# A change to a kernel

A Trainium2 kernel in raw Bass. Each change is traced through the code before it is run; then its result is given, and at the end why.

## The inputs

From the reference program:

~~~python
D_MODEL = 1024
BATCH = 1
SEQ = 1024
DEPTH = 1
N_MIXERS = 2
N_HGRN_LAYERS = (DEPTH + N_MIXERS - 1) // N_MIXERS
N_ATTN_LAYERS = (DEPTH - 1 + N_MIXERS - 1) // N_MIXERS
HGRN_HEAD_DIM = 128
HGRN_HEADS = D_MODEL // HGRN_HEAD_DIM
HGRN_CHUNK = 64
ATTN_HEADS = 16
ATTN_HEAD_DIM = D_MODEL // ATTN_HEADS
DILATED_GROUPS = ((128, 1), (512, 4), (2048, 16))
N_GROUPS = len(DILATED_GROUPS)
ATTN_BLOCK = 128
MLP_HIDDEN = 4 * D_MODEL
NORM_EPS = 1e-6
MIX_WIDTH = D_MODEL
CONV_WIDTH = MIX_WIDTH // 2
CONV_GROUPS = 8
CONV_K = 3
RET_WIDTH = MIX_WIDTH - CONV_WIDTH
RET_HEADS = 4
RET_HEAD_DIM = RET_WIDTH // RET_HEADS
RET_CHUNK = 128
ROPE_BASE = 10000.0
D_FF = 4 * D_MODEL
IN_COLS = 3 * CONV_WIDTH + 4 * RET_WIDTH
_drawn_inputs = setup_inputs
def setup_inputs(seed=0):
    out = dict(first_inputs(seed))
    for name, value in second_inputs(seed + 1).items():
        if name != "x":
            out[name + "_2"] = value
    return out
def setup_inputs(seed=0):
    import zlib
    import numpy as np
    out = dict(_drawn_inputs(seed))
    spreads = {}
    factors = {'hgrn_out_norm': 3.254, 'ret_norm_g_2': 3.215, 'norm_mlp': 2.721, 'conv_norm_g_2': 2.883}
    for name, (base, spread) in spreads.items():
        noise = np.random.default_rng([zlib.crc32(name.encode()), seed]).standard_normal(out[name].shape)
        drawn = base * np.exp(spread * noise) if base else spread * noise
        out[name] = __import__('jax').numpy.asarray(drawn.astype(out[name].dtype))
    for name, factor in factors.items():
        out[name] = (out[name] * factor).astype(out[name].dtype)
    return out
~~~

## The kernel

This version passes the check below. Parts that the changes do not touch are left out, as marked.

~~~python
from contextlib import ExitStack
from dataclasses import dataclass
import numpy as np
import concourse.bass as bass
from concourse import mybir
ALU = mybir.AluOpType
ACT = mybir.ActivationFunctionType
F32 = mybir.dt.float32
F32R = mybir.dt.float32r
U8 = mybir.dt.uint8
P = 128
D = 1024
S = 1024
KT = D // P
HALF = 512
NH = S // HALF
BLK = 128
NB = S // BLK
# ... lines 19 to 24 left out
HEADS1 = D // P
# ... lines 26 to 28 left out
LEVELS = 8
PLAIN_DOWN = (4 + 8 * GROUPS[0] + 4, 4 + 8 * GROUPS[1])
MLP_UNITS = (PLAIN_DOWN[0] + KT, PLAIN_DOWN[1] + PAIRS)
B11, T1, B21, B22, T3, T2, T4 = range(7)
# ... lines 33 to 53 left out
U_PAIRED1 = U_IN1 + 6
# ... lines 55 to 97 left out
    for first, end in ((U_PAIRED1, U_G1), (U_PAIRED, U_OUT2)):
# ... lines 99 to 102 left out
    first = pair_start(u)
# ... lines 104 to 117 left out
T_NORM4 = T_NORM3 + 2
# ... lines 119 to 127 left out
        first = T_HGRN if n == 1 else T_HGRN2 + len(HG_ORDER) * (n - 2)
# ... lines 129 to 131 left out
    at = RET_ORDER.index(name)
# ... lines 133 to 144 left out
    n, stride, first = step
# ... lines 146 to 148 left out
def earlier_uses(step, back=0):
    if isinstance(step, int):
        return (step + back) // 2
    n, stride, first = step
# ... lines 153 to 155 left out
def build(nc, stream, x_t, gains, conv_w, lower_bound, head_rows, head_scalars, rope, ident_in, ones_in, masks_in, x_park, op_park, end1_park, out_t):
    with ExitStack() as ctx:
# ... lines 158 to 168 left out
        def sem(name):
            return ctx.enter_context(nc.semaphore(name))
        KB = 1024
        at_x, at_r0, at_r1 = room(32 * KB), room(88 * KB), room(64 * KB)
        x_res = place("x_res", [P, KT, S], at=at_x)
        x_in = place("x_in", [P, KT, S], at=at_x)
        x_in_at = (2, 3, 4, 5, 0, 1, 6, 7)
# ... lines 176 to 189 left out
        work = place("work", [P, 4, HALF], at=at_work)
# ... lines 191 to 193 left out
        sig = place("sig", [P, NH, HALF], at=at_sig)
# ... lines 195 to 198 left out
        gain = place("gain", [P, 9, KT])
        lb = place("lb", [P, 5, KT])
        cw = place("cw", [P, 3, CONV_TILES])
        tok_rms = place("tok_rms", [P, 2, NB, 2])
        G_MIX1, G_MLP1, G_MIX2, G_MLP2, G_FINAL, G_OUT1, G_OUT2, G_END1, G_END1_MIX2 = range(9)
# ... lines 204 to 208 left out
        def h_part(b, query, half=None):
            first, pairs = (0, NB // 2) if half is None else (half * HALF, NB // 4)
            even, odd = (S, -S) if query else (0, S)
            return bass.AP(tensor=h_kq[b], offset=even + first,
                           ap=[[2 * S, P], [2 * BLK, pairs], [BLK + odd, 2], [1, BLK]])
        def h_block(b, query, c):
            return h_kq[b][:, (c + query) % 2, c * BLK:(c + 1) * BLK]
        def by_chunk(x):
            return x.rearrange("p (j o t) -> p j o t", o=2, t=BLK)
# ... lines 218 to 245 left out
        for op, m, half in ((B11, 4, 0), (T1, 4, 1), (B21, 6, 0), (B22, 6, 1)):
# ... lines 247 to 284 left out
        for op, m, half in ((B11, 0, 0), (B21, 2, 0), (B22, 2, 1)):
# ... lines 286 to 298 left out
        for op, m, half in ((B11, 0, 0), (T4, 0, 1), (B21, 2, 0), (B22, 2, 1)):
# ... lines 300 to 309 left out
        side_ps = ctx.enter_context(nc.psum_tensor("side_ps", [P, 2, S], F32))
# ... lines 311 to 323 left out
        side_done = sem("side_done")
# ... lines 325 to 380 left out
        final_tile = sem("final_tile")
        gained = sem("gained")
        rms_copied = sem("rms_copied")
        last_turned = sem("last_turned")
        chunk_final = sem("chunk_final")
        pool_final = sem("pool_final")
# ... lines 387 to 408 left out
        in1 = PairedStage(U_PAIRED1, IN1_PAIRS, PAIR_BANKS1, PAIR_FREED1, -1, sem("in1_prod"), sem("in1_copied"),
                          sem("in1_used"), sem("in1_sum"), sem("in1_high"), sem("in1_parts"), sem("in1_up_high"),
# ... lines 411 to 446 left out
        QUARTER = HALF // 2
# ... lines 448 to 452 left out
        NORM_CHUNKS = [range(0, 4), range(4, 6), range(6, 8)]
        NORM_TOKENS = [slice(0, HALF), slice(HALF, HALF + QUARTER), slice(HALF + QUARTER, S)]
# ... lines 455 to 460 left out
        def last_home_was(n):
# ... lines 462 to 464 left out
            if n >= WHOLE_PIECES + 2:
                first = 0
# ... lines 467 to 473 stand in the diff
        @block.sync
        def _(sp):
# ... lines 476 to 486 left out
            def load_x(half, k):
                tok = slice(half * HALF, (half + 1) * HALF)
                sp.dma_start(x_in[:, x_in_at[k], tok], x_t[k, :, tok]).then_inc(x_landed[half][k], 16)
# ... lines 490 to 494 left out
            sp.dma_start(lb[:, 0], lower_bound).then_inc(params_in, 16)
# ... lines 496 to 505 left out
            sp.wait_ge(side_done, hgrn_step(HEADS1 + 1, "back") + 1)
# ... lines 507 to 515 left out
            def mlp(u_before, u0, index):
# ... lines 517 to 532 left out
                def group(g):
                    def load(u):
                        load_next(at(g, 8, u0 + u), u % 2)
                    load(6)
                    load(7)
                    fetch_behind(g, 2, 4, 0)
                    fetch_behind(g, 2, 4, 1)
                    load(8)
                    fetch_behind(g, 2, 4, 2)
                    load(9)
                    load(10)
                    swap(g, 0)
                    fetch_op(g, 0)
                    swap(g, 1)
                    load(11)
                    fetch_op(g, 1)
                    load(12)
                    swap(g, 2)
                    fetch_op(g, 2)
                    load(13)
# ... lines 553 to 573 left out
            for k in range(KT):
# ... lines 575 to 577 left out
                sp.dma_start(x_res[:, k], x_t[k]).then_inc(x_again[k], 16)
# ... lines 579 to 597 left out
            for k in range(KT):
                sp.dma_start(x_res[:, k], end1_park[k // 2, :, k % 2]).then_inc(x_again[k], 16)
# ... lines 600 to 602 left out
            def store(k, part):
                tok = NORM_TOKENS[part]
                sp.dma_start(out_t[k, :, tok], x_res[:, k, tok]).then_inc(stored, 16)
            def store_two(k, part):
                tok, ks = NORM_TOKENS[part], slice(k, k + 2)
                sp.dma_start(out_t[ks, :, tok].rearrange("k p t -> p k t"), x_res[:, ks, tok]).then_inc(stored, 16)
            for n in range(KT // 2):
                sp.wait_ge(final_tile, n + 1)
# ... lines 611 to 628 stand in the diff
        def _(pool):
            def split_unit(u, slot, slot_free=None):
                pool.wait_ge(w_landed[slot], (u - slot) * 8 + 16)
                if slot_free is not None:
                    pool.wait_ge(*slot_free)
                elif not (isinstance(u, int) and u < 2):
# ... lines 635 to 724 left out
            def split_paired(s, j):
                u = s.first + 2 * j
                raw, s12_raw = w_raw[:, 0], s12[0]
# ... lines 728 to 777 left out
            def split_mlp(u0, index):
# ... lines 779 to 781 left out
                def group(g, q):
                    split_both(at(g, 8, u0 + 4), at(g, GROUP_PAIRS, q + 3))
                    for p in range(PAIRS):
                        split_pair(at(g, 8, u0 + 6 + p), p % 2, at(g, GROUP_PAIRS, q + 5 + p))
                    in_turn(at(g, 8, u0 + 10), at(g, GROUP_PAIRS, q + 9))
# ... lines 787 to 837 left out
            split_mlp(U_MLP2, 1)
            pool.wait_ge(rms_copied, 1)
# ... lines 840 to 850 stand in the diff
                if half == 0:
                    pe.wait_ge(w_split, u + 1)
                if not (isinstance(u, int) and u < 2):
                    pe.wait_ge(evac, u * 2 + (half - 3))
            def tiles(slot, half, region, ks, count=None, into=None):
                into = prod_ps[:, 2 * slot + half] if into is None else into
# ... lines 857 to 899 left out
            def blocks_128(pair, lhs, rhs, n=NB):
# ... lines 901 to 903 left out
                mm.then_inc(side_done, 1)
            def turn(pair, src, n=NB):
                for c in range(n):
                    mm = nc.tensor.transpose(side_ps[:, pair, c * BLK:(c + 1) * BLK], src(c), ident[:])
                mm.then_inc(side_done, 1)
# ... lines 909 to 947 left out
            def hgrn_steps(n, par):
# ... lines 949 to 952 left out
                def level(number, h, b):
                    if number == 0:
                        pe.wait_ge(qk_ready, h + 1)
                        pair = pair_free(step("L0"))
                        blocks_128(pair, lambda c: h_block(b, False, c), lambda c: h_block(b, True, c))
                        return
                    pe.wait_ge(level_mixed, h * (LEVELS - 1) + number)
                    pair = pair_free(step(f"L{number}"))
                    size = (1 << number) // 2
                    for j in range(NB // 2):
                        moving = bass.AP(tensor=h_kq[b], offset=(2 * j + 1) * BLK,
                                         ap=[[2 * S, P], [S - BLK + size, 2], [2 * size, BLK // (2 * size)],
                                             [1, size]])
                        mm = nc.tensor.matmul(side_ps[:, pair, j * BLK:(j + 1) * BLK], h_mix[:, j], moving,
                                              start=True, stop=True)
                    mm.then_inc(side_done, 1)
                def newer_level(number):
                    if newer:
                        level(number, n - 1, prev)
# ... lines 972 to 1060 left out
            def paired(s, j, after):
# ... lines 1062 to 1066 left out
                def copied(n):
# ... lines 1068 to 1219 left out
            def end_piece_sums(n):
                pe.wait_ge(sq_ready, 81 + n)
                sums = last_sums(work[:, 2 * ((n + 1) % 2)], NORM_TOKENS[2].start, False, n == len(LAST_ORDER) - 1)
                if n == len(LAST_ORDER) - 1:
                    sums.then_inc(side_done, 1)
# ... lines 1225 to 1229 left out
            def end_spread(part):
# ... lines 1231 to 1241 left out
                mm.then_inc(side_done, 1)
            def last_down(u, h_count):
# ... lines 1244 to 1281 left out
                whole(first + 6)
                end_spread(1)
# ... lines 1284 to 1290 stand in the diff
                end_spread(2)
            def mlp(u0, index, before, h_before, t_norm, count, roots):
# ... lines 1293 to 1307 left out
                def fourth(g, p):
# ... lines 1309 to 1311 left out
                    wino(bank_a[p % 2], p % 2, A22, h_op[T4], False).then_inc(down_prod, 1)
                def pairs(g):
                    for p in range(PAIRS):
# ... lines 1315 to 1322 left out
                        wino(bank_b, slot, S1, h_op[T1], True).then_inc(down_prod, 1)
# ... lines 1324 to 1331 left out
                        wino(bank_a[p % 2], slot, S2, h_op[T2], False).then_inc(down_prod, 1)
# ... lines 1333 to 1345 left out
                        wino(bank_a[p % 2], slot, S3, h_op[T3], False).then_inc(prod, 2)
# ... lines 1347 to 1362 left out
                def copied(g, r, n):
# ... lines 1364 to 1442 left out
                def group(g):
                    up_pair(g, 2, 3, 4, near_banks, in_last=lambda: first(g, 0))
                    pairs(g)
                    up_pair(g, 3, 9, 10, far_banks, both_split=False, behind_down=True, fetched=True)
# ... lines 1447 to 1560 left out
        def _(dve):
            def tokens(half):
                return slice(half * HALF, (half + 1) * HALF)
# ... lines 1564 to 1567 left out
            def done_step(step):
                dve.wait_ge(side_done, step_number(step) + 1)
# ... lines 1570 to 1575 left out
                dve.drain()
                nc.vector.reciprocal(one_norm[:, chunks], one_norm[:, chunks]).then_inc(var_ready, 1)
            def take_norm(t):
# ... lines 1579 to 1584 stand in the diff
                    wait_prod(u, half)
                    return bank(slot, half), evac
                j, odd = divmod(u - s.first, 2)
# ... lines 1588 to 1591 left out
                    return c[:], s.used
                if not odd and half == 0:
                    dve.wait_ge(s.copied, 4 * j + 1)
# ... lines 1595 to 1602 stand in the diff
                if half == 1:
                    dve.wait_ge(s.copied, 4 * j + 4)
                    dve.wait_ge(s.prod, 7 * j + 7)
# ... lines 1606 to 1608 left out
            def scaled(dst, u, slot, half, product=None):
# ... lines 1610 to 1612 left out
            nc.vector.memset(sig[:, 0], 0.0).then_inc(warm, 1)
# ... lines 1614 to 1637 left out
            nc.vector.tensor_tensor(lb[:, 1], lb[:, 0], lb[:, 0], ALU.subtract).then_inc(lb_step, 1)
# ... lines 1639 to 1643 left out
            nc.vector.reciprocal(lb[:, 3], lb[:, 2])
            dve.drain()
            nc.vector.tensor_tensor(lb[:, 2], lb[:, 2], lb[:, 3], ALU.mult)
            dve.drain()
# ... lines 1648 to 1653 stand in the diff
            dve.wait_ge(half_spread, 1)
            dve.sem_inc(taken(T_NORM0 + 1), 1)
            def load_masks():
                dve.wait_ge(tables_in, 16 * 3)
                nc.vector.tensor_copy(masks[:], masks_f32[:])
                nc.vector.tensor_tensor(gain[:, G_END1_MIX2], gain[:, G_END1], gain[:, G_MIX2], ALU.mult)
# ... lines 1660 to 1662 left out
            def gate_mul(o, gain_row, h, half, count):
                dve.wait_ge(g_sig, count)
                dve.wait_ge(heads_back, h + 1 if o is ho else HEADS1 + h + 1)
# ... lines 1666 to 1675 left out
            def norm_factor(count):
                dve.wait_ge(o_squared, count)
                nc.vector.tensor_reduce(one_norm, o_sq[:].rearrange("p (c v) -> p c v", c=NB),
                                        mybir.AxisListType.X, ALU.add)
                dve.drain()
                nc.vector.tensor_scalar(one_norm, one_norm, 1.0 / P, EPS, ALU.mult, ALU.add)
                dve.drain()
                nc.vector.reciprocal(one_norm, one_norm).then_inc(var_ready, 1)
            def normed(roots):
                dve.wait_ge(root_ready, roots)
                o = o_keep[:].rearrange("p (c v) -> p c v", c=NB)
                nc.vector.tensor_tensor(o, o, tok_rms[:, 0, :, 0:1].to_broadcast([P, NB, P]), ALU.mult
                                        ).then_inc(o_normed, 1)
# ... lines 1689 to 1694 left out
            def hgrn_iteration(n, par):
# ... lines 1696 to 1714 left out
                def level(b, number):
                    step = hgrn_step(n, f"L{number}")
                    scores = done_step(step).rearrange("p (c t) -> p c t", c=NB)
                    grow(b, number)
                    if number == 0:
                        nc.vector.tensor_tensor(h_s[b][:], scores, ident[:].unsqueeze(1).to_broadcast(
                            [P, NB, BLK]), ALU.mult).then_inc(taken(step), 1)
                    else:
                        h, pairs = 1 << (number - 1), BLK >> number
                        for odd in range(2):
                            block = 1 - odd
                            kept, mask = (x.rearrange(f"p {y} (n two h) -> p {y} n two h", two=2, h=h)[:, :, :, block]
                                          for x, y in ((h_s[b][:, odd::2], "j"),
                                                       (masks[:, odd, number - 1:number], "j")))
                            new = scores[:, 0:NB // 2, block * (BLK // 2):(block + 1) * (BLK // 2)]
                            last = nc.vector.copy_predicated(
                                kept, mask.to_broadcast([P, NB // 2, pairs, h]),
                                new.rearrange("p j (n h) -> p j n h", h=h))
                        last.then_inc(taken(step), 1)
                    dve.drain()
                def newer_level(number):
                    if newer:
                        level(prev, number)
                def group(j):
# ... lines 1739 to 1741 left out
                    unit = u + j // 2
# ... lines 1743 to 1755 left out
                    nc.vector.tensor_tensor(h_part(par, j >= 4, half), by_chunk(src),
                                            by_chunk(inv_rms[:, tokens(half)]), ALU.mult).then_inc(release, 1)
                def second(j):
                    if gates_now:
                        h = 3 * (n - HEADS1) + j // 2
                        gate_mul(ho, G_OUT1, h, j % 2, 2 * h + j % 2 + 1)
                    elif j >= 4:
# ... lines 1763 to 1769 stand in the diff
                def third(j):
                    if gates_now:
# ... lines 1772 to 1774 left out
                        gate_low(h, j % 2, 16 + 2 * h + j % 2 + 1)
                def finish_keys():
# ... lines 1777 to 1784 stand in the diff
                    nc.vector.tensor_copy(h_state[:, 1], kv[:, 0])
                    for c in range(1, NB - 1):
                        dve.drain()
                        last = nc.vector.scalar_tensor_tensor(
                            h_state[:, c + 1], h_state[:, c], h_d[LEVELS - 1][:, c:c + 1], kv[:, c],
                            ALU.mult, ALU.add)
# ... lines 1791 to 1796 stand in the diff
                    rest_of_first_gates()
                newer_level(0)
                group(0)
                newer_level(1)
# ... lines 1801 to 1809 stand in the diff
                    third(0)
                    newer_level(3)
                    second(1)
                    group(2)
                    third(1)
                    newer_level(4)
                    if newer:
                        group(3)
# ... lines 1818 to 1834 left out
                    normed(n)
                    second(4)
                    group(5)
                    third(4)
                    second(5)
                    third(5)
# ... lines 1841 to 1882 stand in the diff
                for kk in range(2):
                    last = nc.vector.scalar_tensor_tensor(
                        in1.raw[op][:, kk], x_in[:, x_in_at[m + kk], tokens(half)], gain[:, G_MIX1, m + kk:m + kk + 1],
                        in1.raw[other][:, kk], ALU.mult, ALU.subtract)
                last.then_inc(in1.t_made, 1)
            def in1_low(op, n):
                dve.wait_ge(in1.t_high, n)
                nc.vector.tensor_tensor(in1.lo[op][:], in1.raw[op][:], in1.hi[op][:].bitcast(F32), ALU.subtract
                                        ).then_inc(in1.t_ready, 1)
            def low_12():
                dve.wait_ge(high_12_back, 2)
                for m in range(2):
                    nc.vector.scalar_tensor_tensor(
                        lo[0][:, m, HALF:S], x_12[:, m], gain[:, G_MIX1, m:m + 1],
                        hi[0][:, m, HALF:S].bitcast(F32), ALU.mult, ALU.subtract).then_inc(b12_back, 1)
# ... lines 1898 to 1911 left out
            def advance(u0, make_operand, gain_row, high_before, sq_before, with_gain=False):
# ... lines 1913 to 1927 left out
                for m in range(KT):
                    for half in range(NH):
# ... lines 1930 to 1932 left out
                        nc.vector.tensor_tensor(x_res[:, m, tokens(half)], bank(m % 2, half),
                                                x_res[:, m, tokens(half)], ALU.add).then_inc(evac, 1)
# ... lines 1935 to 1943 left out
            def weight_sums(landed, slot_free, slot):
                dve.wait_ge(w_landed[slot], landed)
                dve.wait_ge(*slot_free)
                raw, made = w_raw[:, slot], s12[slot]
# ... lines 1948 to 1951 left out
            def more_weight_sums(slot, slot_free=None):
                raw, made = w_raw[:, slot], s34[slot]
# ... lines 1954 to 2461 left out
            def last_advance(u0):
# ... lines 2463 to 2465 left out
                def take(n):
# ... lines 2467 to 2470 left out
                    nc.vector.tensor_tensor(x_res[:, m, first:first + size], last_home(n),
                                            x_res[:, m, first:first + size], ALU.add).then_inc(evac, 1)
                def add(n):
# ... lines 2474 to 2478 left out
                    nc.vector.tensor_tensor(total, total, work[:, 2 * ((n + 1) % 2), 0:size], ALU.add)
                def summed():
                    dve.drain()
# ... lines 2482 to 2490 stand in the diff
                        nc.vector.scalar_tensor_tensor(x, x, gain[:, G_FINAL, m:m + 1], rms, ALU.mult, ALU.mult
                                                       ).then_inc(final_tile, 1)
                def variance(part):
                    chunks = NORM_CHUNKS[part]
                    factor(T_NORM4 + 2 * part, slice(chunks.start, chunks.stop))
# ... lines 2496 to 2514 left out
                finals(0, range(2, 3))
# ... lines 2516 to 2519 left out
                take(first + 6)
                add(first + 5)
# ... lines 2522 to 2530 stand in the diff
        def _(act):
            act.dma_start(gain[:, 0:8], gains).then_inc(gains_in, 16)
            def tokens(half):
                return slice(half * HALF, (half + 1) * HALF)
            act.wait_ge(warm, 1)
            nc.scalar.activation(sig[:, 1, 0:8], sig[:, 0, 0:8], ACT.Square)
            act.wait_ge(gains_in, 16)
            def high_part(src, m, half, gain_row):
                at_m = x_in_at[m] if src is x_in else m
                nc.scalar.activation(hi[0][:, m, tokens(half)], src[:, at_m, tokens(half)], ACT.Copy,
                                     scale=gain[:, gain_row, m:m + 1]).then_inc(u_high, 1)
            def first_square(n):
                if n >= 4:
                    act.wait_ge(sq_added, n - 3)
                nc.scalar.activation(work[:, n % 4], x_in[:, x_in_at[n % KT], tokens(n // KT)], ACT.Square).then_inc(sq_ready, 1)
# ... lines 2546 to 2559 left out
            nc.scalar.activation(lb[:, 2], lb[:, 1], ACT.Exp).then_inc(lb_step, 1)
            def root(count, view):
                act.wait_ge(var_ready, count)
                nc.scalar.activation(view, view, ACT.Sqrt).then_inc(root_ready, 1)
# ... lines 2564 to 2574 stand in the diff
            def sigmoid_g(u0, h, half):
                act.wait_ge(*written(u0 + h, half))
                nc.scalar.activation(sig[:, half], g_in[:, half], ACT.Sigmoid).then_inc(g_sig, 1)
# ... lines 2578 to 2584 left out
            def in_copy(s, j, n, event):
# ... lines 2586 to 2591 left out
                nc.scalar.activation(s.c[c][:], prod_ps[:, s.banks[j][name]], ACT.Copy).then_inc(s.copied, 1)
# ... lines 2593 to 2596 left out
            def copy_u2(s, j):
                in_copy(s, j, 3, 4)
            def copy_u3(s, j):
                in_copy(s, j, 4, 5 if j == s.reordered else 6)
            def in_high_raw(s, j):
                if j >= s.pairs:
                    return
                u = s.first + 2 * j
                act.wait_ge(w_landed[0], u * 8 + 16)
                if j:
                    act.wait_ge(s.prod, 7 * (j - 1) + 3)
                else:
                    act.wait_ge(prod, 2 * u - 2)
                nc.scalar.activation(w_hi[:, 0, 0:4], w_raw[:, 0, 0:4], ACT.Copy).then_inc(s.high, 1)
# ... lines 2611 to 2622 left out
            def gather(b, head, number):
                h = 1 << (number - 1)
                first, second = (x[b].rearrange("p (j odd n two h) -> p j odd n two h", j=NB // 2, odd=2, two=2, h=h)
                                 for x in h_side)
                mix = h_mix[:].rearrange("p j (n two h) -> p j n two h", two=2, h=h)
                act.wait_ge(level_fed, head * LEVELS + number)
                nc.scalar.activation(mix[:, :, :, 0], first[:, :, 0, :, 0], ACT.Copy)
                nc.scalar.activation(mix[:, :, :, 1], second[:, :, 1, :, 1], ACT.Copy).then_inc(level_mixed, 1)
            def done_step(step):
                act.wait_ge(side_done, step_number(step) + 1)
# ... lines 2633 to 2635 left out
            def take_v(n):
                step = hgrn_step(n, "v")
                nc.scalar.activation(h_v[:].rearrange("p c v -> p (c v)"), done_step(step), ACT.Copy
                                     ).then_inc(taken(step), 1)
# ... lines 2640 to 2649 left out
            def take_back(n):
                step = hgrn_step(n, "back")
                nc.scalar.activation(ho[:, n - 2], done_step(step), ACT.Copy).then_inc(taken(step), 1)
                act.drain()
                act.sem_inc(heads_back, 1)
            def q_sigmoid(n, part):
                q, par = 3 * n + 2, n % 2
                half = halves_of(q)[part]
                act.wait_ge(*written(q, half))
                nc.scalar.activation(by_chunk(sig[:, half]), h_part(par, True, half), ACT.Sigmoid).then_inc(q_sig, 1)
            def f_sigmoids(n, part):
                unit, par = 3 * n + 1, n % 2
                half = halves_of(unit)[part]
                act.wait_ge(*written(unit, half))
                f = h_part(par, False, half)
                nc.scalar.activation(by_chunk(h_d[0][:, tokens(half)]), f, ACT.Sigmoid)
                nc.scalar.activation(f, f, ACT.Sigmoid, scale=-1.0).then_inc(gates, 1)
            def newer_gather(n, number):
                gather((n - 1) % 2, n - 1, number)
            def in1_high(op, made):
                act.wait_ge(in1.t_made, made)
                nc.scalar.activation(in1.hi[op][:], in1.raw[op][:], ACT.Copy).then_inc(in1.t_high, 1)
            def high_12():
                act.wait_ge(x_12_back, 32)
                act.wait_ge(prod, 2 * U_G1 - 2)
                for m in range(2):
                    nc.scalar.activation(hi[0][:, m, HALF:S], x_12[:, m], ACT.Copy, scale=gain[:, G_MIX1, m:m + 1]
                                         ).then_inc(high_12_back, 1)
            def first_iteration():
                for part in range(NH):
# ... lines 2680 to 2697 stand in the diff
                newer_gather(1, LEVELS - 1)
                q_sigmoid(1, 1)
                act.wait_ge(prod, 2 * U_PAIRED1)
                in1_high(T4, 4)
# ... lines 2702 to 2741 stand in the diff
                copy_p1(in1, j)
                newer_gather(n, 2)
                copy_p5(in1, j)
                newer_gather(n, 3)
                in_high_raw(in1, j + 1)
                copy_u2(in1, j)
                f_sigmoids(n, 0)
                newer_gather(n, 4)
                in_high_s12(in1, j + 1)
                f_sigmoids(n, 1)
                take_o(n)
                newer_gather(n, 5)
                copy_u3(in1, j)
                root(n, one_norm)
                q_sigmoid(n, 0)
                newer_gather(n, 6)
# ... lines 2758 to 2771 stand in the diff
                high_y(j // 2, j % 2, 0)
            prev = HEADS1 - 1
            take_v(HEADS1)
# ... lines 2775 to 2817 left out
            def advance(u0, make_operand, gain_row, with_gain=False):
                for m in range(KT):
                    for half in range(NH):
# ... lines 2821 to 2826 left out
                        if with_gain:
                            nc.scalar.activation(work[:, slot + 1], x_res[:, m, tokens(half)], ACT.Square,
                                                 scale=gain[:, G_END1, m:m + 1]).then_inc(sq_ready, 1)
# ... lines 2830 to 2848 left out
            def advance_to_mlp(u0, index, gain_row):
# ... lines 2850 to 2854 left out
                def scale(m, half):
                    op = (B21, B22)[half] if m >= 2 else (B11, T3)[half]
                    nc.scalar.activation(xop_raw[op][:, m % 2], x_res[:, m, tokens(half)], ACT.Copy,
                                         scale=gain[:, gain_row, m:m + 1]).then_inc(x_scaled, 1)
# ... lines 2859 to 2884 left out
            def mlp(u0, index, count, finish):
# ... lines 2886 to 2998 left out
                def scale_new():
                    row = (G_MLP1, G_MLP2)[index]
                    for op, m, half in ((B11, 4, 0), (B12, 4, 1), (B21, 6, 0)):
                        for kk in range(2):
                            part = nc.scalar.activation(y_raw[op][:, kk], x_res[:, m + kk, tokens(half)], ACT.Copy,
                                                        scale=gain[:, row, m + kk:m + kk + 1])
# ... lines 3005 to 3104 left out
            def in_scale(op, m, half):
                for kk in range(2):
                    last = nc.scalar.activation(in_raw[op][:, kk], x_res[:, m + kk, tokens(half)], ACT.Copy,
                                                scale=gain[:, G_END1_MIX2, m + kk:m + kk + 1])
# ... lines 3109 to 3243 left out
            def last_squares(u0):
# ... lines 3245 to 3247 left out
                def square(n):
                    m, first, size = LAST_ORDER[n]
# ... lines 3250 to 3260 stand in the diff
                    square(n)
                last_root(0)
                square(first + 2)
                act.wait_ge(side_done, T_NORM4 + 2)
                nc.scalar.activation(work[:, 1], side_ps[:, (T_NORM4 + 1) % 2, 0:HALF], ACT.Copy).then_inc(rms_copied, 1)
# ... lines 3266 to 3276 stand in the diff
                act.drain()
                for c in range(2):
                    tok = NORM_TOKENS[2]
                    nc.scalar.activation(x_res[:, 2 * c:2 * c + 2, tok],
                                         turned_homes[c].rearrange("p (k t) -> p k t", k=2), ACT.Copy,
                                         scale=tok_rms[:, 0, NORM_CHUNKS[2].start + c, 0:1]).then_inc(chunk_final, 1)
                for c in range(2):
                    tok, ks = NORM_TOKENS[2], slice(2 * c, 2 * c + 2)
                    act.wait_ge(chunk_final, c + 1)
                    act.dma_start(out_t[ks, :, tok].rearrange("k p t -> p k t"), x_res[:, ks, tok]).then_inc(stored, 16)
            mlp(U_MLP2, 1, roots + 1, last_squares)
def pair_index(p, name):
    first = ("P1", "P5", "P6", "P2", "P3")
# ... lines 3290 to 3301 left out
def retention_constants():
    scale = np.float32(P ** -0.5)
# ... lines 3304 to 3319 left out
    half = P // 2
# ... lines 3321 to 3324 left out
def unit(w, row, col):
# ... lines 3326 to 3405 left out
    last, chunks, tiles = 3 * S // 4, 2, 4
# ... lines 3407 to 3412 left out
~~~

## The check

Each version is built for the chip and then run in the instruction-level simulator with its race detector on. The run must end, and the outputs must be finite and agree with the reference within bounds. A version can fail by a data race, a semaphore race, a deadlock, NaN or inf, wrong values, a read of memory that it has not written, or a refusal by the build. The simulator fills memory that was never written with NaN and refuses most reads of bytes that still belong to an earlier tile.

## Change 1, to the kernel above

~~~diff
--- before.py
+++ after.py
@@ -467,7 +467,6 @@
             return [p for p in range(WHOLE_PIECES) if p < n and LAST_ORDER[p][0] % 2 == m % 2
                     and LAST_ORDER[p][1] == first][-1]
         TURNED_TILES = 4
-        POOL_QUARTERS = (4, 5, 6)
         turned_homes = [banks[5], banks[1]]
         last_rms = banks[3][:, 0:QUARTER]
         block = ctx.enter_context(nc.Block())
@@ -611,18 +610,12 @@
                 store(n, 0)
                 sp.wait_ge(pool_final, n + 1)
                 store(KT // 2 + n, 0)
-            sp.wait_ge(final_tile, KT // 2 + 2)
-            store_two(0, 1)
-            sp.wait_ge(pool_final, KT // 2 + 2)
-            store_two(4, 1)
-            sp.wait_ge(final_tile, KT // 2 + 4)
-            store_two(2, 1)
-            sp.wait_ge(pool_final, KT // 2 + 3)
-            sp.wait_ge(final_tile, KT // 2 + 5)
-            store_two(6, 1)
-            sp.wait_ge(final_tile, KT // 2 + 7)
+            for n in range(KT // 2):
+                sp.wait_ge(final_tile, KT // 2 + 2 * n + 2)
+                store_two(2 * n, 1)
+            sp.wait_ge(final_tile, KT + KT // 2 + 2)
             store_two(TURNED_TILES, 2)
-            sp.wait_ge(final_tile, KT // 2 + 9)
+            sp.wait_ge(final_tile, KT + KT)
             store_two(TURNED_TILES + 2, 2)
             sp.wait_ge(stored, 16 * (KT + KT // 2 + 4))
         @block.gpsimd
@@ -840,11 +833,6 @@
             for m in range(KT // 2, KT):
                 nc.gpsimd.tensor_tensor(x_res[:, m, 0:HALF], x_res[:, m, 0:HALF], work[:, 1], ALU.mult
                                         ).then_inc(pool_final, 1)
-            pool.wait_ge(gained, KT + len(POOL_QUARTERS))
-            pool.wait_ge(rms_copied, 2)
-            for m in POOL_QUARTERS:
-                nc.gpsimd.tensor_tensor(x_res[:, m, NORM_TOKENS[1]], x_res[:, m, NORM_TOKENS[1]], work[:, 3, 0:QUARTER],
-                                        ALU.mult).then_inc(pool_final, 1)
         @block.tensor
         def _(pe):
             def begin(u, slot, half):
@@ -1284,7 +1272,7 @@
                 whole(first + 7)
                 end_base_sums()
                 end_piece_sums(len(LAST_ORDER) - 2)
-                pe.wait_ge(gained, KT + len(POOL_QUARTERS))
+                pe.wait_ge(gained, KT)
                 turn_chunk(0)
                 end_piece_sums(len(LAST_ORDER) - 1)
                 turn_chunk(1)
@@ -1579,6 +1567,9 @@
                 factor(t)
                 nc.vector.tensor_copy(inv_rms[:], done_step(t + 1)).then_inc(taken(t + 1), 1)
                 dve.drain()
+            def first_two(s, j):
+                dve.wait_ge(s.copied, 4 * j + 3)
+                nc.vector.tensor_tensor(s.c[2][:], s.c[2][:], s.c[1][:], ALU.add)
             def got(u, slot, half):
                 s = paired_stage(u)
                 if s is None:
@@ -1595,8 +1586,8 @@
                     dve.wait_ge(s.prod, 7 * j + 3)
                     return add(s.c[0], b_w)
                 if not odd:
-                    dve.wait_ge(s.copied, 4 * j + 3)
-                    nc.vector.tensor_tensor(s.c[2][:], s.c[2][:], s.c[1][:], ALU.add)
+                    if s is in2:
+                        first_two(s, j)
                     dve.drain()
                     dve.wait_ge(s.prod, 7 * j + (5 if j != s.reordered else 6))
                     return add(s.c[2], b_z)
@@ -1648,6 +1639,8 @@
             nc.vector.tensor_tensor(lb[:, 3], lb[:, 2], lb[:, 2], ALU.subtract)
             dve.drain()
             nc.vector.tensor_scalar(lb[:, 4], lb[:, 3], -1.0, 1.0, ALU.mult, ALU.add)
+            dve.drain()
+            nc.vector.tensor_scalar(lb[:, 2], lb[:, 4], float(P) ** -0.5, None, ALU.mult)
             factor(T_NORM0)
             nc.vector.tensor_copy(inv_rms[:, 0:HALF], done_step(T_NORM0 + 1)[:, 0:HALF])
             dve.drain()
@@ -1763,7 +1756,8 @@
                         dve.wait_ge(q_sig, n * 2 + (j - 3))
                         half = halves_of(u + 2)[j - 4]
                         q = h_part(par, True, half)
-                        last = nc.vector.tensor_tensor(q, q, by_chunk(sig[:, half]), ALU.mult)
+                        last = nc.vector.scalar_tensor_tensor(q, q, lb[:, 2, n:n + 1], by_chunk(sig[:, half]),
+                                                              ALU.mult, ALU.mult)
                         if j == 5:
                             last.then_inc(qk_ready, 1)
                             dve.drain()
@@ -1777,8 +1771,6 @@
                     dve.wait_ge(gates, n * 2 + 2)
                     at = slice(n, n + 1)
                     nc.vector.tensor_scalar(h_d[0][:], h_d[0][:], lb[:, 4, at], lb[:, 3, at], ALU.mult, ALU.add)
-                    nc.vector.tensor_scalar(h_part(par, False), h_part(par, False), lb[:, 4, at], float(P) ** -0.5,
-                                            ALU.mult, ALU.mult)
                 def states():
                     step = hgrn_step(n, "kv")
                     kv = done_step(step).rearrange("p (c v) -> p c v", c=NB)
@@ -1791,6 +1783,41 @@
                     last.then_inc(taken(step), 1)
                     dve.drain()
                     dve.sem_inc(states_ready, 1)
+                def first_pair_of(unit):
+                    first_two(in1, (unit - U_PAIRED1) // 2)
+                if 2 <= n < HEADS1:
+                    level(par, LEVELS - 1)
+                    group(0)
+                    newer_level(0)
+                    if par:
+                        group(1)
+                        newer_level(1)
+                    else:
+                        first_pair_of(u)
+                        newer_level(1)
+                        group(1)
+                    states()
+                    newer_level(2)
+                    group(2)
+                    newer_level(3)
+                    if par:
+                        first_pair_of(u + 1)
+                    group(3)
+                    finish_keys()
+                    newer_level(4)
+                    norm_factor(n - 1)
+                    group(4)
+                    newer_level(5)
+                    normed(n)
+                    if not par:
+                        first_pair_of(u + 2)
+                    newer_level(6)
+                    second(4)
+                    if n == HEADS1 - 1:
+                        low_12()
+                    group(5)
+                    second(5)
+                    return
                 if older:
                     level(par, LEVELS - 1)
                 if n == HEADS1 + 1:
@@ -1801,9 +1828,6 @@
                 group(1)
                 if older:
                     states()
-                if n == 1:
-                    in1_combine(T1, 0, 1, T1)
-                    in1_combine(T3, 2, 1, T3)
                 newer_level(2)
                 if gates_now:
                     second(0)
@@ -1841,42 +1865,32 @@
                     return
                 group(2)
                 if n == 1:
+                    in1_combine(T1, 0, 1, T1)
+                newer_level(3)
+                if n == 1:
+                    in1_combine(T3, 2, 1, T3)
+                newer_level(4)
+                group(3)
+                if n == 1:
                     in1_combine(T2, 2, 1, T1)
+                newer_level(5)
+                group(4)
+                if n == 1:
                     dve.drain()
                     in1_combine(T4, 2, 0, T2)
-                newer_level(3)
-                if n < 2:
-                    newer_level(4)
-                    group(3)
-                    if n == 1:
-                        in1_low(T1, 1)
-                    newer_level(5)
-                    group(4)
-                    finish_keys()
-                    if n == 1:
-                        in1_low(T2, 3)
-                    newer_level(6)
-                    second(4)
-                    if n == 1:
-                        in1_low(T3, 3)
-                    group(5)
-                    second(5)
-                    if n == 1:
-                        in1_low(T4, 4)
-                    return
-                group(3)
-                newer_level(4)
-                norm_factor(n - 1)
-                group(4)
-                newer_level(5)
-                normed(n)
+                finish_keys()
+                if n == 1:
+                    in1_low(T1, 1)
+                newer_level(6)
                 second(4)
-                finish_keys()
-                if n == HEADS1 - 1:
-                    low_12()
+                if n == 1:
+                    in1_low(T2, 3)
                 group(5)
-                newer_level(6)
+                if n == 1:
+                    in1_low(T3, 3)
                 second(5)
+                if n == 1:
+                    in1_low(T4, 4)
             def in1_combine(op, m, half, other):
                 if op == T1:
                     dve.wait_ge(in1.scaled, 2)
@@ -2482,9 +2496,9 @@
                     dve.sem_inc(norm_sum, 1)
                 def finals(part, tiles):
                     rms = done_step(T_NORM4 + 2 * part + 1)[:, NORM_TOKENS[part]] if part < 2 else last_rms
-                    if part < 2:
-                        dve.wait_ge(rms_copied, part + 1)
-                    else:
+                    if part == 0:
+                        dve.wait_ge(rms_copied, 1)
+                    elif part == 2:
                         done_step(T_NORM4 + 5)
                     for m in tiles:
                         x = x_res[:, m, NORM_TOKENS[part]]
@@ -2522,9 +2536,9 @@
                 summed()
                 finals(0, range(3, 4))
                 take(first + 7)
-                finals(1, range(0, 3))
+                finals(1, range(0, 2))
                 variance(2)
-                finals(1, (3, KT - 1))
+                finals(1, range(2, KT))
                 finals(2, range(TURNED_TILES, KT))
             mlp(U_MLP2, 1, 2 * KT, T_NORM3, last_advance)
         @block.scalar
@@ -2564,11 +2578,6 @@
             for half in range(NH):
                 act.wait_ge(prod, half + 1)
                 nc.scalar.activation(h_v_t[0][:, tokens(half)], prod_ps[:, half], ACT.Copy).then_inc(evac, 1)
-            for op, half in ((T1, 0), (T3, 1)):
-                for m in range(2):
-                    last = nc.scalar.activation(in1.raw[op][:, m], x_in[:, x_in_at[m], tokens(half)], ACT.Copy,
-                                                scale=gain[:, G_MIX1, m:m + 1])
-                last.then_inc(in1.scaled, 1)
             root(1, one_norm)
             act.wait_ge(side_done, T_NORM0 + 2)
             nc.scalar.activation(inv_rms[:, HALF:S], side_ps[:, 1, HALF:S], ACT.Copy).then_inc(half_spread, 1)
@@ -2680,18 +2689,24 @@
                     f_sigmoids(0, part)
                 for part in range(NH):
                     q_sigmoid(0, part)
+            def first_operands():
+                for op, half in ((T1, 0), (T3, 1)):
+                    for m in range(2):
+                        last = nc.scalar.activation(in1.raw[op][:, m], x_in[:, x_in_at[m], tokens(half)], ACT.Copy,
+                                                    scale=gain[:, G_MIX1, m:m + 1])
+                    last.then_inc(in1.scaled, 1)
             def second_iteration():
                 newer_gather(1, 1)
                 newer_gather(1, 2)
-                in1_high(T1, 1)
-                in1_high(T3, 2)
                 newer_gather(1, 3)
                 f_sigmoids(1, 0)
                 newer_gather(1, 4)
+                in1_high(T1, 1)
+                f_sigmoids(1, 1)
+                in1_high(T3, 2)
+                newer_gather(1, 5)
+                in_high_raw(in1, 0)
                 in1_high(T2, 3)
-                newer_gather(1, 5)
-                f_sigmoids(1, 1)
-                in_high_raw(in1, 0)
                 newer_gather(1, 6)
                 q_sigmoid(1, 0)
                 in_high_s12(in1, 0)
@@ -2702,40 +2717,39 @@
             def even_iteration(n, j):
                 copy_p1(in1, j)
                 if n > 2:
-                    take_back(n - 1)
-                    newer_gather(n - 1, LEVELS - 1)
+                    q_sigmoid(n - 1, 1)
                 copy_p5(in1, j)
+                take_v(n)
                 if n == 2:
                     in_high_more(in1, j)
-                take_v(n)
                 in_high_raw(in1, j + 1)
+                newer_gather(n, 1)
                 copy_u2(in1, j)
                 take_k(n)
-                newer_gather(n, 1)
                 in_high_s12(in1, j + 1)
                 copy_u3(in1, j)
                 newer_gather(n, 2)
                 newer_gather(n, 3)
                 in_high_more(in1, j + 1)
                 f_sigmoids(n, 0)
+                newer_gather(n, 4)
                 copy_p1(in1, j + 1)
                 f_sigmoids(n, 1)
                 take_o(n)
                 copy_p5(in1, j + 1)
-                newer_gather(n, 4)
                 newer_gather(n, 5)
                 root(n, one_norm)
                 in_high_raw(in1, j + 2)
                 q_sigmoid(n, 0)
+                copy_u2(in1, j + 1)
                 newer_gather(n, 6)
-                copy_u2(in1, j + 1)
                 in_high_s12(in1, j + 2)
-                q_sigmoid(n, 1)
                 take_back(n)
                 newer_gather(n, LEVELS - 1)
                 copy_u3(in1, j + 1)
             def odd_iteration(n, j):
                 take_v(n)
+                q_sigmoid(n - 1, 1)
                 in_high_more(in1, j)
                 newer_gather(n, 1)
                 take_k(n)
@@ -2758,14 +2772,15 @@
                 in_high_more(in1, j + 1)
                 if n == HEADS1 - 1:
                     high_12()
-                q_sigmoid(n, 1)
+                newer_gather(n, LEVELS - 1)
+                take_back(n)
             first_iteration()
+            first_operands()
             second_iteration()
             for n in range(2, HEADS1, 2):
                 even_iteration(n, 3 * (n // 2 - 1))
                 odd_iteration(n + 1, 3 * (n // 2 - 1) + 2)
-            take_back(HEADS1 - 1)
-            newer_gather(HEADS1 - 1, LEVELS - 1)
+            q_sigmoid(HEADS1 - 1, 1)
             def gate_sigmoid(j):
                 sigmoid_g(U_G1, j // 2, j % 2)
             def gate_high(j):
@@ -3250,11 +3265,10 @@
                     act.wait_ge(evac, 2 * u0 + n + 1)
                     nc.scalar.activation(work[:, 2 * ((n + 1) % 2), 0:size], x_res[:, m, first:first + size],
                                          ACT.Square).then_inc(sq_ready, 1)
-                    part = 2 if m < TURNED_TILES and first == HALF else [s.start for s in NORM_TOKENS].index(first)
-                    if m < TURNED_TILES and part == 2 or m >= TURNED_TILES and part == 0 or \
-                            m in POOL_QUARTERS and part == 1:
+                    own = m < TURNED_TILES and first == HALF or m >= TURNED_TILES and first == 0
+                    if own:
                         act.drain()
-                        x = x_res[:, m, NORM_TOKENS[part]]
+                        x = x_res[:, m, NORM_TOKENS[2] if first else NORM_TOKENS[0]]
                         nc.scalar.activation(x, x, ACT.Copy, scale=gain[:, G_FINAL, m:m + 1]).then_inc(gained, 1)
                 first = WHOLE_PIECES
                 for n in range(first + 2):
@@ -3266,11 +3280,7 @@
                 for n in range(first + 3, first + 5):
                     square(n)
                 last_root(1)
-                square(first + 5)
-                act.wait_ge(side_done, T_NORM4 + 4)
-                nc.scalar.activation(work[:, 3, 0:QUARTER], side_ps[:, (T_NORM4 + 1) % 2, NORM_TOKENS[1]], ACT.Copy
-                                     ).then_inc(rms_copied, 1)
-                for n in range(first + 6, first + 8):
+                for n in range(first + 5, first + 8):
                     square(n)
                 last_root(2)
                 act.wait_ge(last_turned, 2)
~~~

### Trace

1. The hunks in order.
   - POOL_QUARTERS goes.
   - SP stores 4 pairs of part 1 on new `final_tile` values.
   - Pool's part-1 multiplies go.
   - The PE `gained` wait drops to KT.
   - `first_two` is split out of `got`, inline only for in2.
   - `lb[:, 2]` becomes lb4·P^-0.5, and q is multiplied by it in `second`.
   - `finish_keys` stops scaling k.
   - DVE gets its own order for 2 <= n < 8.
   - The n == 1 combines and lows move.
   - `finals` changes its waits and tile ranges.
   - ACT's `first_operands` moves, and ACT orders change in second, even and odd iterations.
   - ACT's last squares lose the quarter gains and the second `rms_copied`.

2. Tail counts. DVE increments `final_tile` 4 times for part 0, then 2, then 6 for part 1, then 4: 16. SP waits 6, 8, 10, 12 for part 1. Tiles run 0..7, so value 4+2n+2 covers tiles 2n and 2n+1. It then waits 8+4+2 = 14 and 16. All are reached exactly. `stored`: 8 + 4 + 2 on SP and 2 on ACT make 16, and `16 * (KT + KT // 2 + 4)` is 256. Closed.

3. `gained`: m >= 4 with first == 0 gives 4 and m < 4 with first == HALF gives 4, total 8 = KT. The second set scales columns 768:1024 that `turn_chunk` reads, so the PE wait covers them. Is the gain for m = 4, 5, 6 of part 1 applied once? ACT's scale is gone and `finals(1, range(2, KT))` applies `gain[:, G_FINAL, m:m + 1]` with rms. Once each.

4. Could ACT and DVE now meet in the part-1 rms bank? The ACT copy from `side_ps[:, (T_NORM4 + 1) % 2, NORM_TOKENS[1]]` is deleted, so `rms_copied` 2 has no purpose. DVE reads after `done_step(T_NORM4 + 3)`. The part-2 spread uses `last_rms = banks[3]`, not this bank. Part 0 keeps its wait on ACT's copy. Closed. ACT's squares of part 1 precede the sums that lead to this spread, so the in-place overwrite is ordered.

5. The key factor. Before, k = sigmoid(-f)·lb4·P^-0.5; now q carries it, as `scalar_tensor_tensor(q, q, lb[:, 2, n:n + 1], ...)`. The factor is per partition (head channel) and constant in time. Scores sum over that channel, and the decays and `h_state` keep it, so moving it to q is exact in algebra. `lb[:, 2]` is written after a drain from `lb[:, 4]`; its earlier value fed only lb3 and lb4. It is read many drained instructions later. lb is [P, 5, KT], and n runs 0..7: in range. The operands are SBUF, three free dims, as the replaced `tensor_tensor` had. The Trainium skill lists three 3-D patterns for one two-tensor layout but does not name this op.
   With k no longer scaled by DVE, is PE's read of it ordered? `finish_keys` still waits `gates` 2n+2 before `qk_ready` is raised. Yes.

6. `first_two` coverage. U_PAIRED1 is U_IN1+6, so with u = 3n and n=2: unit 6 gives pair 0, u+2 = 8 gives pair 1. n=3: unit 10, pair 2. n=4: pairs 3, 4; n=5: 5; n=6: 6, 7; n=7: unit 22, pair 8. Each is done once, between its two groups: n=2 has group(0), `first_pair_of(u)`, group(1); u+2 is before group(5); odd is before group(3). The drain in `got` follows. Closed. The half order from `halves_of` is unseen.

7. n == 1. Combines run T1, T3, T2, T4 and `t_made` counts 1, 2, 3, 4; ACT highs run T1(1), T3(2), T2(3), T4(4). Lows wait 1, 3, 3, 4. T4 reads T2 after `dve.drain()`. T2 reads T1 after the drains of `newer_level`. ACT: gather 4 needs level 3, after T1's combine; `f_sigmoids(1, 1)` needs group(3), after level 4, which needs only gather 4. Gather 5 precedes `in_high_raw`. No cycle. `first_operands` precedes the gathers, so `in1.scaled` 2 arrives.

8. DVE/ACT cycle, even n. DVE stops in `first_pair_of(u)` on `copy_u2(j)`; ACT before that needs gather 1, fed by `newer_level(0)`, already run. DVE stops in `finish_keys` on `f_sigmoids(n, 1)`; ACT before it needs gather 4 (level 3 done), `copy_p1(j+1)`. The former order had that copy ahead of gather 4, so PE makes P1 without L4. Closed. `first_pair_of(u + 2)` needs `copy_u2(j+1)`, which follows gather 5, root and `q_sigmoid(n, 0)`; group(4) is done. DVE side closes.
   `finish_keys` now precedes levels 4 to 6. It writes `h_d[0]`, which the ACT sigmoid already overwrites; levels 0 and 1 have consumed it.

9. PE side: ACT now does `copy_u2(in1, j + 1)` before `newer_gather(n, 6)`. If PE issued L6 before that pair's U2, PE would wait for `level_mixed` while ACT waits for PE. The PE order is in lines left out and is not altered. The printed former DVE order took group(5), which needs U2, before `newer_level(6)`, which suggests U2 is early. Not decided, no fault shown.

10. The deferred `q_sigmoid(n, 1)`. DVE waits for it in `second(5)`. For n = 3 and 5 ACT reaches it after `take_back(n)` and `copy_p1` of the next pair, for n = 7 after `take_back(n)` alone. The former code copied P1 ahead of `newer_gather(n - 1, LEVELS - 1)`, so P1 does not need L7. For even n it follows `take_v(n+1)`; this holds if PE turns v before L0, which waits `qk_ready`. HG_ORDER is left out. The value and use of `sig` are unchanged.

11. L7 gather at the end of odd n waits for `level_fed`, raised by `newer_level(6)` after `done_step` of L6, so `h_mix` is free. For n=7 `high_12` comes ahead of it and DVE's `low_12` waits for `high_12`; level 6 is already past. Closed.

12. No certain fault appears. The riskiest new access is the deferred `q_sigmoid` against `second(5)`; `dve.wait_ge(q_sig, n * 2 + (j - 3))` orders the data, and its progress depends on the unprinted PE order. The forecast is a pass, with a deadlock as the remaining risk.

Verdict before the run: it passes the check (chance of passing: 69 in 100).

### Result

The version was refused by the build.

~~~text
AssertionError: scalar_tensor_tensor: in0 lowers to [[2048, 128], [256, 2], [-896, 2], [1, 128]], which has 3 free dimensions of more than one element; the compiler back end takes at most two besides the partition dimension (contiguous dimensions merge: slice or rearrange the operand so that they do, or issue one scalar_tensor_tensor per outer index) (the compiler back end: "ScalarTensorTensor instruction requires 2D or 3D inputs")
  line 1548, in build: @block.vector
  line 1912, in _: hgrn_iteration(0, 0)
  line 1885, in hgrn_iteration: second(4)
  line 1759, in second: last = nc.vector.scalar_tensor_tensor(q, q, lb[:, 2, n:n + 1], by_chunk(sig[:, half]),
~~~

## Trying a fix

The build refuses the operand `in0` of the new query product, first reached by `second(4)` of `hgrn_iteration(0, 0)`. `h_part(par, True, half)` has a partition step of 2*S = 2048, then NB//4 = 2 pairs at 2*BLK = 256, two blocks at BLK - S = -896, and 128 unit-step columns. The negative block step prevents a merge, so three free dimensions remain; `scalar_tensor_tensor` takes two. Step 5 counted those three but took the acceptance of the replaced `tensor_tensor` as enough. Replacing it with `scalar_tensor_tensor` set off the refusal. A repair must keep the factor in the product and give each instruction two free dimensions. Splitting at the block index of both inputs does so at this single site. The other printed `scalar_tensor_tensor` calls use flatter operands.

~~~diff
--- before.py
+++ after.py
@@ -1757,6 +1757,8 @@
                         half = halves_of(u + 2)[j - 4]
                         q = h_part(par, True, half)
-                        last = nc.vector.scalar_tensor_tensor(q, q, lb[:, 2, n:n + 1], by_chunk(sig[:, half]),
-                                                              ALU.mult, ALU.mult)
+                        for odd in range(2):
+                            last = nc.vector.scalar_tensor_tensor(
+                                q[:, :, odd], q[:, :, odd], lb[:, 2, n:n + 1], by_chunk(sig[:, half])[:, :, odd],
+                                ALU.mult, ALU.mult)
                         if j == 5:
                             last.then_inc(qk_ready, 1)
~~~

Each instruction now has free dimensions [256, 2] and [1, 128] for `q` and for `sig`, which the build accepts. The two products touch disjoint blocks, so neither needs the other's result. `last` is the second one, and `qk_ready` still rises once, at j == 5. No buffer or count grows. The remaining risk is what the refusal hid: the new order of DVE and ACT against PE lines left out, where a deadlock or race could still appear. Chance of passing: 70 in 100.

The patched version passed the check.

The pass confirms that the split at the block index satisfies the build and that the run ends with agreeing values; the patched version was not run on a chip. The patch cures the fault for the check. It keeps the factor on q and adds no wait; what it gives up is one instruction per half, now two. The reordered DVE and ACT code passed only as a whole, so no hunk is proven alone. The sentence that a repair must keep the factor in the product is too strict: a separate `tensor_scalar` on q is another way to apply it, since `tensor_scalar` took a pattern of three free dimensions from `h_part` before the change.

## Why change 1 failed

The deciding rule comes from the message: `scalar_tensor_tensor` takes at most two free dimensions besides the partition, counted after contiguous ones merge. Before the change, the same query pattern went through `tensor_tensor`, and k's factor through `tensor_scalar` on `h_part(par, False)`, which also has three free dimensions. The choice of instruction protected those lines.

On a chip. The build refuses this version, so no program exists and nothing reaches a chip.

The trace in hindsight. Step 5 went wrong. It wrote "The operands are SBUF, three free dims, as the replaced `tensor_tensor` had", and checked no limit of the new instruction, which carried the legality of one instruction over to another. It also said that the Trainium skill does not name this op; the VectorE page does name `scalar_tensor_tensor`, among the ops whose SBUF inputs are compared by start partition.

The printed code gave the shape in full: `ap=[[2 * S, P], [2 * BLK, pairs], [BLK + odd, 2], [1, BLK]]`. The `scalar_tensor_tensor` calls printed in full elsewhere use `in1.raw[op][:, kk]`, `h_state[:, c]`, `x_12[:, m]` or a token slice of `x_res`, none with three unmerged free dimensions. A first use on `h_part` among the printed calls called for doubt.

Steps 9 and 10 left the PE order undecided as a deadlock risk. The patched version keeps those orders and ended its run, so that risk did not materialise in the check. The counts in steps 2, 3 and 6 stand. Step 12 was wrong to find no certain fault and to leave a deadlock as the remaining risk, because the refused operand was in the diff.

To carry over. When a change gives an operand to an instruction that did not take it before, as with `scalar_tensor_tensor` in place of `tensor_tensor`, write out the lowered pattern of each operand, merge what is contiguous, leave out dimensions of one element, and check the count against that instruction's own limit, which for `scalar_tensor_tensor` is two besides the partition dimension.
